# A change to a kernel

A Trainium2 kernel in raw Bass. Each change is traced through the code before it is run; then its result is given, and at the end why.

## The inputs

From the reference program:

~~~python
D_MODEL = 1024
BATCH = 1
SEQ = 256
DEPTH = 4
N_MIXERS = 3
EXPAND = 2
D_INNER = EXPAND * D_MODEL
CONF_KERNEL = 31
SHORT_KERNEL = 3
FOX_HEADS = 16
FOX_HEAD_DIM = D_INNER // FOX_HEADS
Q_BLOCK = 128
NORM_EPS = 1e-6
N_A = (DEPTH + 2) // 3
N_B = (DEPTH + 1) // 3
N_C = DEPTH // 3
DEPTH_2 = 1
HEAD_DIM = 64
REL_BUCKETS = 32
REL_MAX_DIST = 2048
A_HEADS = 8
A_IDX_HEADS = 4
A_IDX_DIM = 64
A_TOPK_MAX = 256
B_HEADS = 8
B_KV_HEADS = 2
B_GROUP = B_HEADS // B_KV_HEADS
B_CMP_LEN = 32
B_CMP_STRIDE = 16
B_SEL_LEN = 64
B_SEL_TOPK_MAX = 16
B_WINDOW = 512
B_Q_BLOCK = 64
C_GROUPS = ((128, 1), (512, 4), (2048, 16))
C_HEADS_PER_GROUP = 4
C_HEADS = C_HEADS_PER_GROUP * len(C_GROUPS)
C_PAD = 2048
REL_HEADS = A_HEADS + B_HEADS + C_HEADS
D_FF = ((8 * D_MODEL + 3 * 256 - 1) // (3 * 256)) * 256
IN_TOTAL = sum(IN_SIZES)
_gather_rows = jax.vmap(lambda a, i: a[i])
_drawn_inputs = setup_inputs
def setup_inputs(seed=0):
    out = dict(first_inputs(seed))
    for name, value in second_inputs(seed + 1).items():
        if name != "x":
            out[name + "_2"] = value
    return out
def setup_inputs(seed=0):
    import zlib
    import numpy as np
    out = dict(_drawn_inputs(seed))
    spreads = {}
    factors = {'a_conv_b': 3.17,
     'a_ln_b': 5.69,
     'b_q_norm': 3.242,
     'b_k_norm': 3.532,
     'qk_norm_g_2': 2.785}
    for name, (base, spread) in spreads.items():
        noise = np.random.default_rng([zlib.crc32(name.encode()), seed]).standard_normal(out[name].shape)
        drawn = base * np.exp(spread * noise) if base else spread * noise
        out[name] = jnp.asarray(drawn.astype(out[name].dtype))
    for name, factor in factors.items():
        out[name] = (out[name] * factor).astype(out[name].dtype)
    return out
~~~

## The kernel

This version passes the check below. Parts that the changes do not touch are left out, as marked.

~~~python
from contextlib import ExitStack
import numpy as np
import concourse.bass as bass
from concourse import mybir
F32 = mybir.dt.float32
F32R = mybir.dt.float32r
ALU = mybir.AluOpType
ACT = mybir.ActivationFunctionType
AX = mybir.AxisListType.X
P = 128
S = 256
TB = S // P
D = 1024
KD = D // P
E = 2048
KE = E // P
NEG = -1e30
EPS = 1e-6
# ... lines 19 to 24 stand in the diff
HD = 64
TOPK = 64
A_H, IDX_H, B_H, B_G, C_H, C_SLOTS, C_GROUPS = 8, 4, 8, 2, 12, 4, ((128, 1), (512, 4), (2048, 16))
# ... lines 28 to 78 left out
def program(nc, t, out):
    ctx = ExitStack()
    with ctx:
# ... lines 82 to 95 left out
        sqb = sb("sqb", KD * S)[:, :].rearrange("p (k t) -> p k t", t=S)
        xhl = sb("xhl", 2 * KD * S, dt=F32R)[:, :].rearrange("p (k s t) -> p k s t", s=2, t=S)
        xh, xl = xhl[:, :, 0, :], xhl[:, :, 1, :]
# ... lines 99 to 114 left out
        vb_flat = sb("vb", TB * E)
# ... lines 116 to 121 left out
        def mixt(i):
            if i < 8:
                return sqb[:, i:i + 2, :]
# ... lines 125 to 129 left out
        convw = sb("convw", 2 * TAPS * KE)
        taps = convw[:, :].rearrange("p (j k c) -> p j k c", j=2, k=TAPS)
# ... lines 132 to 140 left out
        UPW = TAPS - 1 + S
# ... lines 142 to 185 left out
        xh_done = sem("xh_done")
# ... lines 187 to 204 left out
        xn_done = sem("xn_done")
# ... lines 206 to 209 left out
        def wait(eng, s, value):
            if value > 0:
                eng.wait_ge(s, value)
# ... lines 213 to 217 left out
        def unit_in(w, segments, dve=False, plain=False):
            parts, at = [], 0
            for c0, n in segments:
                parts.append((KD, at, n, w[:, c0:c0 + n].rearrange("(k p) n -> p k n", p=P)))
                at += n
            units.append((at, parts))
            cut(len(units) - 1, True, dve, plain)
            return len(units) - 1
        def unit_block(w, nk, c0, dve=True):
            wd = UNIT // nk
            units.append((wd, [(nk, 0, wd, w[:, c0:c0 + wd].rearrange("(k p) n -> p k n", p=P))]))
            cut(len(units) - 1, True, dve, cols_of=wd // 2)
            return len(units) - 1
        def unit_rows(w, k0, nk, c0, width, per, dve=True):
            src = w[k0 * P:(k0 + nk) * P, c0:c0 + width].rearrange("(k p) n -> p k n", p=P)
            units.append((width, [(nk, 0, width, src)]))
# ... lines 234 to 244 left out
        def cut(u, by_columns, dve, plain=False, rows_of=None, cols_of=P):
            first_half.append(len(halves))
# ... lines 247 to 253 left out
            for i, (ap, k, n) in enumerate(pieces):
                halves.append((u, ap, k, n, dve == ALL or (dve and len(halves) % 2 == 0)))
                if not plain:
                    splits.append(len(halves) - 1)
                n_hi.append(len(splits))
        def hs(u):
            return range(first_half[u], first_half[u + 1] if u + 1 < len(first_half) else len(halves))
        def last(u):
            return hs(u)[-1]
        def is_split(h):
            return n_hi[h] > (n_hi[h - 1] if h else 0)
        def ahead(u):
            q = n_hi[last(u)] - is_split(last(u)) + HALVES - 1
            plain = [v for v in range(u, len(units)) if not is_split(last(v))][:1]
            hs_ = [h for h in splits[:q + 1] if not plain or halves[h][0] < plain[0] + RING]
            return hs_[-1] if hs_ else -1
# ... lines 270 to 274 left out
        def landed(eng, u):
            before = sum(len(units[v][1]) for v in range(u % RING, u + 1, RING))
            eng.wait_ge(unit_loaded[u % RING], 16 * (before - (u % RING == 0)))
        def n_dve(h):
            return sum(halves[i][4] for i in splits[:n_hi[h]])
# ... lines 280 to 286 left out
        def hi_to(act, h_last):
            while hi_at[0] <= min(h_last, len(halves) - 1):
                h = hi_at[0]
                hi_at[0] += 1
                if not is_split(h):
                    continue
                u, src, k, n, _ = halves[h]
                landed(act, u)
                q = n_hi[h] - 1
                if q >= HALVES:
                    act.wait_ge(half_done, splits[q - HALVES] + 1)
                nc.scalar.copy(piece(whi, h)[:, :, 0:n], src).then_inc(hi_done, 1)
        def lo_to(eng, engine, at, mine, done, h_last):
            while at[0] <= min(h_last, len(halves) - 1):
                h = at[0]
                u, src, k, n, dve = halves[h]
                if is_split(h) and dve == mine:
                    eng.wait_ge(hi_done, n_hi[h])
                    engine.tensor_tensor(piece(wlo, h)[:, :, 0:n], src, piece(whi, h)[:, :, 0:n].bitcast(F32),
# ... lines 306 to 309 left out
        def lo_pool_to(pool, h_last):
            lo_to(pool, nc.gpsimd, pool_at, False, lo_pool, h_last)
        groups = []
        def group(free):
            groups.append(free)
            return len(groups) - 1
        def take_bank(pe, g):
            if g >= 2:
                wait(pe, *groups[g - 2])
            return bank[g % 2]
        NPH = 6
        def plan_out(w, nk, dve="all", late="all"):
            return [(kb, g, unit_in(w[kb * D:(kb + 1) * D, :], [(2 * g * P, 2 * P)], late if kb else dve))
# ... lines 323 to 325 left out
        u_done, sg_done, sz_done = sem("u_done"), sem("sg_done"), sem("sz_done")
        tmp_done, tap_done, conv_done = sem("tmp_done"), sem("tap_done"), sem("conv_done")
# ... lines 328 to 332 left out
        def plan_conf(ph, j):
            w = t["a_w_in"][j]
            n = {"ph": ph, "j": j}
            n["vg"], n["z"] = [], []
            def z_group(i):
# ... lines 338 to 344 stand in the diff
                z_group(i)
            n["out"] = plan_out(t["a_w_out"][j], KE)
            return n
# ... lines 348 to 351 left out
        def evicted(kind, h):
            return (f_ev, 2 * FOX_PAIRS.index((kind, h // 4)) + 2)
        def plan_fox(ph):
            w = t["b_w_in"][0]
            n = {"ph": ph}
            n["f"] = unit_in(w, [(4 * E, FH)], ALL)
            n["qk"] = [[unit_rows(w, 2 * i, 2, (G % 2) * E + G // 2 * 8 * P, 8 * P, 1) for i in range(4)] for G in range(4)]
            n["slots"] = []
            for s, (kind, i) in enumerate(FOX_PAIRS):
                c0 = (3 if kind == "z" else 2) * E + i * 4 * P
# ... lines 362 to 366 left out
        def plan_short(ph):
            w = t["c_w_in"][0]
            n = {"ph": ph, "uc": [], "bz": []}
            for c in range(KE):
                n["uc"].append((group((c_cu, c + 1)), unit_in(w, [(c * P, P), (2 * E + c * P, P)], ALL)))
                n["bz"].append((group((y_raw, 32 + c + 1)), unit_in(w, [(E + c * P, P), (3 * E + c * P, P)], ALL)))
# ... lines 373 to 380 left out
        def plan_mixers(ph):
# ... lines 382 to 394 left out
            for i, (kind, segments) in enumerate(order):
                u = (unit_rows(w, 0, KD, segments[0][0], 2 * P, 4, False) if i in NAT_SPLIT
                     else unit_in(w, segments, i < 6 and ALL, plain=(kind == "nat")))
                n["in"].append((kind, group((m_ev, i + 1) if i < 4 else (m_raw, i - 3)), u))
            n["mix"] = [(group((m_mix, 8 * i + 2 * d + 2)), unit_in(w, [(OFF_MIX + br * D + d * 2 * P, 2 * P)], ALL if br == 0 else True))
                        for i, br in enumerate((2, 1, 0)) for d in range(4)]
            n["br"] = []
            for name, nk, y0, l0 in (("c", 2, 8, (12, 13)), ("b", 4, 10, (14, 15, 20, 21)), ("a", 4, 14, (8, 9, 10, 11))):
# ... lines 403 to 406 left out
                for d in range(4):
                    n["br"].append((at[d // per], d % per * 2 * P, d % per == per - 1, list(zip(ys, l0))))
# ... lines 409 to 412 left out
        def plan_ffn(ph):
            w = t["w_ffn_in_2"][0]
            n = {"ph": ph}
            n["gu"] = [(group((y_raw, 64 + i + 1)), unit_in(w, [(i * P, P), (FF + i * P, P)], ALL)) for i in range(KF)]
# ... lines 417 to 426 left out
        def rms_square(act, ph, g):
            act.wait_ge(x_done, 4 * ph + g + 1)
            nc.scalar.activation(sqb[:, 2 * g:2 * g + 2, :], xT[:, 2 * g:2 * g + 2, :], ACT.Square).then_inc(sq_done, 1)
        sq_folded = sem("sq_folded")
        def rms_fold(dve, ph, i):
            dve.wait_ge(sq_done, 4 * ph + i + 2)
# ... lines 433 to 439 stand in the diff
            act.wait_ge(x_done, 4 * ph + g + 1)
            for k in (2 * g, 2 * g + 1):
                nc.scalar.activation(xh[:, k, :], xT[:, k, :], ACT.Identity, scale=norm_g(GAIN[ph], k)).then_inc(rh_done, 1)
        def raw_low(dve, ph, g):
            for k in (2 * g, 2 * g + 1):
                dve.wait_ge(rh_done, KD * RAW.index(ph) + k + 1)
                nc.vector.scalar_tensor_tensor(xl[:, k, :], xT[:, k, :], norm_g(GAIN[ph], k), xh[:, k, :].bitcast(F32),
# ... lines 447 to 498 left out
        def first_norm_act(act):
            nc.scalar.activation(x_warm, eps, ACT.Sqrt)
            for i in range(2):
                act.wait_ge(x_loaded[i], 16)
                nc.scalar.activation(sqb[:, 2 * i:2 * i + 2, :].rearrange("p k t -> p (k t)"), xnat[:, 0, halves_of(i)], ACT.Square,
# ... lines 504 to 511 left out
        def first_norm_dve(dve):
            for i in range(2):
                dve.wait_ge(x_loaded[i], 16)
                at = xnat[:, 1, halves_of(i)]
                nc.vector.scalar_tensor_tensor(sqb[:, 4 + 2 * i:6 + 2 * i, :].rearrange("p k t -> p (k t)"), at, 1.0, at, ALU.mult, ALU.mult,
# ... lines 517 to 527 left out
            for k in range(KD):
                if k == 0:
                    dve.wait_ge(rstd_spread, 1)
                elif k % 2 == 0:
                    dve.wait_ge(x_done, k // 2 + 1)
                nc.vector.scalar_tensor_tensor(sqb[:, k, :], xT[:, k, :], norm_g(GAIN[0], k), bank[7][:, 0:S], ALU.mult, ALU.mult)\
# ... lines 534 to 558 left out
        def between_halves(pe):
# ... lines 560 to 564 left out
            act.wait_ge(ss_done, ph + 1)
            nc.scalar.activation(std[:, 0:S], rms_bank[ph][:, 0:S], ACT.Sqrt, scale=1.0 / D, bias=eps).then_inc(std_done, 1)
        def norm_high(act, ph, g, u):
# ... lines 568 to 581 stand in the diff
            for k in (0, 1, 6, 7):
                if k == 6:
                    pe.wait_ge(sq_done, 4 * ph + k // 2 + 1)
                mm = nc.tensor.matmul(rms_bank[ph][:, 0:S], ones, sqb[:, k, :], start=(k == 0), stop=(k == 7))
# ... lines 586 to 590 left out
        def norm_dve_all(dve, ph, ks=range(KD)):
            for k in ks:
                nc.vector.scalar_tensor_tensor(sqb[:, k, :], xT[:, k, :], norm_g(GAIN[ph], k), rr[:, 0:S],
                                               ALU.mult, ALU.mult).then_inc(xr_done, 1)
        def raw_scale(dve, ph, i, g, u, to):
            group_done(dve, u)
# ... lines 597 to 600 left out
        def proj_raw(pe, g, u, ph, opens=False, ends=False):
            b = f_bank if g is None else take_bank(pe, g)
            for a, h in enumerate(hs(u)):
# ... lines 604 to 606 left out
                for k in range(KD):
                    if opens and a == 0:
                        pe.wait_ge(rl_done, KD * RAW.index(ph) + k + 1)
                    nc.tensor.matmul(o, wh[:, k, :], xh[:, k, :], start=(k == 0), stop=False)
                    nc.tensor.matmul(o, wh[:, k, :], xl[:, k, :], start=False, stop=False)
                    mm = nc.tensor.matmul(o, wl[:, k, :], xh[:, k, :], start=False, stop=(k == KD - 1))
                    if ends and h == last(u) and k in (1, 3, 5):
# ... lines 614 to 624 left out
        def proj_T(pe, g, u, first=False, ph=0, at=None, at_k=None, between=None):
            b = at if at is not None else take_bank(pe, g)
            for a, h in enumerate(hs(u)):
                o = b[:, a * S:(a + 1) * S]
                if is_split(h):
                    split_ready(pe, h)
                    wh, wl = piece(whi, h), piece(wlo, h)
                elif (u, a) == (0, 0):
                    pe.wait_ge(first_landed, 16)
                else:
                    landed(pe, u)
                for k in range(KD):
                    if first and a == 0 and is_split(h):
                        pe.wait_ge(xn_done, 4 * RESPLIT.index(ph) + k // 2 + 1)
                    elif first and a == 0:
                        pe.wait_ge(xr_done, KD * ph + k + 1)
                    if not is_split(h):
                        mm = nc.tensor.matmul(o, halves[h][1][:, k, :], sqb[:, k, :], start=(k == 0), stop=(k == KD - 1))
                        if at_k and (a, k) in at_k:
                            at_k[a, k]()
                        continue
                    nc.tensor.matmul(o, wh[:, k, :], xh[:, k, :], start=(k == 0), stop=False)
                    nc.tensor.matmul(o, wh[:, k, :], xl[:, k, :], start=False, stop=False)
                    mm = nc.tensor.matmul(o, wl[:, k, :], xh[:, k, :], start=False, stop=(k == KD - 1))
                mm.then_inc(half_done, 1)
                if between and a == 0:
                    between(pe)
        def wide_banks(m):
            return (bank[2], bank[3]) if m % 2 == 0 else (bank[0], bank[1])
        def proj_wide(pe, m, u, first=False, ph=0):
            for o, h in zip(wide_banks(m), hs(u)):
                split_ready(pe, h)
                wh, wl = piece(whi, h), piece(wlo, h)
                for k in range(KD):
                    if first and h == hs(u)[0]:
                        pe.wait_ge(xn_done, 4 * RESPLIT.index(ph) + k // 2 + 1)
# ... lines 661 to 671 left out
        def proj_N(pe, g, u):
# ... lines 673 to 675 left out
            for tb in range(TB):
                for k in range(KD):
                    mm = nc.tensor.matmul(b[:, tb * S:tb * S + w], sqb[:, k, tb * P:(tb + 1) * P], raw(u, KD)[:, k, :],
                                          start=(k == 0), stop=(k == KD - 1))
            mm.then_inc(half_done, len(hs(u)))
        def proj_N_split(pe, g, u):
            b = take_bank(pe, g)
            for a, h in enumerate(hs(u)):
                split_ready(pe, h)
                wh, wl = piece(whi, h), piece(wlo, h)
                for tb in range(TB):
                    o, ts = b[:, tb * S:(tb + 1) * S], slice(tb * P, (tb + 1) * P)
                    for k in range(4):
                        first, end = a == 0 and k == 0 and tb == 0, a == 1 and k == 3
                        nc.tensor.matmul(o, xh[:, 4 * a + k, ts], wh[:, k, :], start=first, stop=False, skip_group_check=True)
                        nc.tensor.matmul(o, xh[:, 4 * a + k, ts], wl[:, k, :], start=False, stop=False, skip_group_check=True)
                        mm = nc.tensor.matmul(o, xl[:, 4 * a + k, ts], wh[:, k, :], start=False, stop=end, skip_group_check=True)
# ... lines 693 to 698 left out
        def out_unit(pe, n, i, hi, lo, nk, ready, base):
            kb, g, u = n["out"][i]
            b = out_bank(n, g)
            if i == 0 and n.get("by_k"):
                for k in range(KD):
                    pe.wait_ge(ready, base + k + 1)
                    for a, h in enumerate(hs(u)):
# ... lines 706 to 714 left out
            for a, h in enumerate(hs(u)):
# ... lines 716 to 718 left out
                for k in range(KD):
# ... lines 720 to 722 left out
                    first, end = kk == 0 and a == 0, kk == nk - 1
                    nc.tensor.matmul(o, wh[:, k, :], hi[:, kk, :], start=first, stop=False, skip_group_check=True)
# ... lines 725 to 727 left out
        def out_pe_ffn(pe, n):
            for d in range(2):
                for k0, u in n["out"][d]:
                    for i, h in enumerate(hs(u)):
# ... lines 732 to 747 left out
        def group_done(eng, u):
            eng.wait_ge(half_done, last(u) + 1)
        def act_ahead(act, u):
            hi_to(act, ahead(u))
        def dve_ahead(dve, u):
            lo_dve_to(dve, ahead(u))
        def out_act(act, n):
            end = n["out"][-1][0]
            for kb, g, u in n["out"]:
# ... lines 757 to 760 left out
                act_ahead(act, u)
        def out_dve(dve, n):
            end = n["out"][-1][0]
            for kb, g, u in n["out"]:
                if kb < end or g < 3:
                    dve_ahead(dve, u)
                if kb == end:
# ... lines 768 to 771 left out
                    group_done(dve, u)
# ... lines 773 to 778 left out
        def out_act_ffn(act, n):
            for us in n["out"]:
                for _, u in us:
                    act_ahead(act, u)
        def out_dve_ffn(dve, n):
            for d in range(2):
                for _, u in n["out"][d]:
                    dve_ahead(dve, u)
                for tb in range(TB):
                    if tb == 0:
                        dve.wait_ge(nat_done, d + 1)
                    else:
                        group_done(dve, n["out"][d][-1][1])
# ... lines 792 to 796 left out
        def y_slot(eng, m):
            wait(eng, y_split, m - 2)
# ... lines 799 to 808 left out
        OUT_BESIDE = {8: 0, 13: 1}
        TILE_GROUPS = [(0,), (1,), (2,)] + [(c, c + 1) for c in range(3, KE - 1, 2)] + [(KE - 1,)]
        SIGMOIDS = {0: (1,), 1: (2,), 2: (3, 4)} | {c: (c + 2,) for c in range(3, KE - 2)}
# ... lines 812 to 817 stand in the diff
        l_negm, l_msq, l_var, l_rstd = (small[:, 212 + 2 * i:214 + 2 * i] for i in range(4))
        l_warm = small[:, 220:221]
        l_diag = [tmp[:, 2 * i:2 * i + 2, :].rearrange("p r w -> p (r w)")[:, 0:S] for i in range(2)]
# ... lines 821 to 823 left out
        def conf_z(act, n, i):
            u = n["z"][i][1]
            group_done(act, u)
            nc.scalar.activation(zb[:, 2 * i:2 * i + 2, :], z_bank(n, i)[:, :].rearrange("p (a t) -> p a t", t=S),
                                 ACT.Silu).then_inc(sz_done, 1)
        def conf_act(act, n):
# ... lines 830 to 832 left out
            else:
                rms_act(act, n["ph"])
            def sigmoid(c):
# ... lines 836 to 849 stand in the diff
                if j == 0 and c == 2:
                    tables_copy(act, (2, 3))
            def square(c):
                act.wait_ge(conv_done, j * KE + c + 1)
                wait(act, sqm_done, j * (KE // 2) + (c - 3) // 2 + 1 if c >= 3 else 0)
                nc.scalar.activation(csq[:, c % 3, :], yb[:, c, :], ACT.Square).then_inc(sqd_done, 1)
# ... lines 856 to 862 stand in the diff
                        if c == KE - 2:
                            conf_z(act, n, 1)
                    if i == 2 * TAPS_POOL // 3:
                        for s in SIGMOIDS.get(c, ())[1:]:
# ... lines 867 to 874 stand in the diff
                    nc.scalar.activation(tmp[:, m % 4, :], src, ACT.Identity, scale=taps[:, j, k, c:c + 1],
                                         bias=bias).then_inc(tmp_done, 1)
# ... lines 877 to 891 left out
            for c in range(KE + 2):
                if c >= 2:
                    y_high(act, n["y0"] + c - 2, y_hi[:, c - 2, :])
                if c >= KE:
                    continue
                if c in Z_BESIDE:
                    conf_z(act, n, Z_BESIDE[c])
                if c in OUT_BESIDE:
                    hi_to(act, last(n["out"][OUT_BESIDE[c]][2]))
# ... lines 901 to 909 left out
                act.dma_start(skew[h0:h0 + nh, :, :], src).then_inc(skew_written, 16)
        def conf_pool(pool, n):
# ... lines 912 to 921 stand in the diff
                        if c < 5:
                            pool.wait_ge(raw_done, 3 * j + c - 1)
                        else:
                            pool.wait_ge(conv_done, j * KE + c - 1)
                    if i >= 4:
                        pool.wait_ge(tap_done, first + (1 if i == 4 else 4 if i == 5 else i - 1))
# ... lines 928 to 935 stand in the diff
                pool.wait_ge(act_done, j * KE + c + 1)
                wait(pool, sz_done, j * 8 + c // 2 + 1)
                nc.gpsimd.tensor_tensor(y_slot(pool, n["y0"] + c), yb[:, c, :], zb[:, c, :], ALU.mult).then_inc(y_raw, 1)
            lo_pool_to(pool, last(n["out"][-1][2]))
        def conf_dve(dve, n):
# ... lines 941 to 943 left out
            for r in range(4):
                nc.vector.memset(up[:, r, 0:TAPS - 1], 0.0).then_inc(pad_done, 1)
# ... lines 946 to 948 left out
            else:
                rms_dve(dve, n["ph"])
                norm_dve_all(dve, n["ph"])
                g, u = n["vg"][0]
                raw_scale(dve, n["ph"], 0, g, u, bank[g % 2][:, :])
            def gated(c):
# ... lines 955 to 961 stand in the diff
            ended = {}
            def join(gi):
                cs = TILE_GROUPS[gi]
                for a, c in enumerate(cs):
# ... lines 966 to 968 left out
                    if len(cs) == 2:
                        nc.vector.tensor_tensor(yb[:, c, :], acc[gi % 2][:, a, :], accp[:, c % 2, 0, :], ALU.add).then_inc(done, 1)
                        continue
# ... lines 972 to 979 left out
            for gi, cs in enumerate(TILE_GROUPS):
                for c in cs:
                    dve.wait_ge(u_done, j * KE + c + 1)
# ... lines 983 to 986 left out
                to = acc[gi % 2]
                prev = [None, None]
# ... lines 989 to 994 stand in the diff
                            shifted(2)
                    if pair and i == 16 and cs[0] + 3 < KE:
# ... lines 997 to 1000 left out
                        gated(c + 1)
                    if c == 2 and i == 7:
# ... lines 1003 to 1008 stand in the diff
                        ins = nc.vector.scalar_tensor_tensor(to[:, a, :], src, w, shift, ALU.mult, ALU.add)
                    elif prev[a] is None:
# ... lines 1011 to 1030 left out
            chain(dve, nc.vector.tensor_scalar(l_negm, l_sums[:, :, 0], -1.0 / E, None, ALU.mult))
            chain(dve, nc.vector.tensor_tensor(l_msq, l_negm, l_negm, ALU.mult))
            nc.vector.scalar_tensor_tensor(l_var, l_sums[:, :, 1], 1.0 / E, l_msq, ALU.mult, ALU.subtract).then_inc(var_done, 1)
# ... lines 1034 to 1049 left out
            for q in range(KE // 2 + 2):
# ... lines 1051 to 1055 left out
                for c in (2 * q - 1, 2 * q):
                    if c in OUT_BESIDE:
                        lo_dve_to(dve, last(n["out"][OUT_BESIDE[c]][2]))
# ... lines 1059 to 1062 left out
        def conf_pe(pe, n):
# ... lines 1064 to 1078 left out
                pe.wait_ge(stat_diag, 4 * j + 2 * i + 2)
                nc.tensor.matmul(bank[3 - i][:, 0:S], ones, l_diag[i], start=True, stop=True).then_inc(stat_spread, 1)
            for c in range(KE):
# ... lines 1082 to 1088 stand in the diff
                    tables(pe, (2 * c - 2, 2 * c - 1))
                if j == 0 and c == 3:
# ... lines 1091 to 1096 left out
                if c in Z_BEHIND:
                    i = Z_BEHIND[c]
                    wait(pe, sz_done, j * 8 + i if i else 0)
                    proj_T(pe, *n["z"][i], at=z_bank(n, i))
            proj_T(pe, *n["z"][2])
            pair_sums(5)
            pe.wait_ge(shift_done, j + 1)
            proj_T(pe, *n["z"][3], at=z_bank(n, 3))
            pe.wait_ge(sz_done, j * 8 + 2)
            proj_T(pe, *n["z"][4], at=z_bank(n, 4), at_k={(1, 1): lambda: pair_sums(6)})
            proj_T(pe, *n["z"][5], at_k={(0, 2): lambda: pair_sums(7), (0, 7): stats_turned, (1, 3): lambda: spread(0), (1, 6): lambda: spread(1)})
            proj_T(pe, *n["z"][6])
            proj_T(pe, *n["z"][7])
            out_pe(pe, n, y_hi, y_lo, KE, y_split, n["y0"])
        class Jobs:
            def __init__(self, name, jobs, o_done, o_base=0, tr_banks=(4, 5), o_banks=(6, 7), paired=False, slots=None):
                self.jobs, self.tr_banks, self.o_banks, self.paired = jobs, tr_banks, o_banks, paired
                self.slots = slots or [Lb[:, i, :] for i in range(6)]
                self.first = [sum(len(x["parts"]) for x in jobs[:i]) for i in range(len(jobs) + 1)]
# ... lines 1116 to 1118 left out
                self.n_laid = [2 * sum(1 for x in jobs[:i] for part in x["parts"] if "lay" in part) for i in range(len(jobs) + 1)]
# ... lines 1120 to 1132 left out
            def summed(self, p):
                if not self.paired or p < 0:
                    return p + 1
                j = max(i for i in range(len(self.jobs)) if self.first[i] <= p)
                j0 = j - self.jobs[j]["half"]
                return self.first[j0] + 2 * (p - self.first[j]) + self.jobs[j]["half"] + 1
# ... lines 1139 to 1141 left out
        def qk_pe(pe, A, j, ready=None):
# ... lines 1143 to 1145 left out
            for i, part in enumerate(job["parts"]):
                p = A.first[j] + i
                wait(pe, A.ttr_done, 2 * (p - 1))
# ... lines 1149 to 1157 left out
        def lay_dve(dve, A, j):
            for i, part in enumerate(A.jobs[j]["parts"]):
                p = A.first[j] + i
                if "lay" in part:
                    wait(dve, A.tr_done, p - 5)
                    for tb, (c0, c1) in enumerate(BLOCKS):
                        part["lay"](A.slot(p)[:, c0:c1], tb).then_inc(A.bias_laid, 1)
        def scores_dve(dve, A, j):
            job = A.jobs[j]
            r = j % 3
            for i, part in enumerate(job["parts"]):
                p = A.first[j] + i
# ... lines 1170 to 1172 left out
                else:
                    wait(dve, A.tr_done, p - 5)
# ... lines 1175 to 1179 left out
            dve.wait_ge(A.ttr_done, 2 * A.first[j + 1])
# ... lines 1181 to 1191 left out
        def qk_pair_pe(pe, A, J, i):
# ... lines 1193 to 1197 left out
            wait(pe, A.ttr_done, 2 * (A.first[2 * J] + 2 * i))
# ... lines 1199 to 1214 left out
        def scores_pair_dve(dve, A, J, i):
            dve.wait_ge(A.s_ready, A.first[2 * J] + 2 * i + 2)
            wait(dve, A.nm_done, 2 * J)
            for a in range(2):
                j = 2 * J + a
                part = A.jobs[j]["parts"][i]
                p = A.first[j] + i
                wait(dve, A.tr_done, p + 1 - len(A.slots))
# ... lines 1223 to 1226 left out
        def max_pair_dve(dve, A, J):
            dve.wait_ge(A.ttr_done, 2 * A.first[2 * J + 2])
            for j in (2 * J, 2 * J + 1):
                max_dve(dve, A, j)
        def exps_act(act, A, j):
# ... lines 1232 to 1234 left out
            for i, part in enumerate(job["parts"]):
                p = A.first[j] + i
# ... lines 1237 to 1240 left out
        def norm_dve(dve, A, j):
# ... lines 1242 to 1244 left out
            dve.wait_ge(A.exp_done, 2 * A.first[j + 1])
# ... lines 1246 to 1254 left out
            for i, part in enumerate(job["parts"]):
                p = A.first[j] + i
# ... lines 1257 to 1260 left out
        def tr_pe(pe, A, j):
            for i, part in enumerate(A.jobs[j]["parts"]):
                p = A.first[j] + i
                pe.wait_ge(A.norm_done, 2 * p + 2)
                wait(pe, A.pt_copied, p + 1 - len(A.tr_banks))
# ... lines 1266 to 1273 left out
        def pt_act(act, A, j):
            for i, part in enumerate(A.jobs[j]["parts"]):
                p = A.first[j] + i
                act.wait_ge(A.tr_done, p + 1)
                wait(act, A.pv_done, A.summed(p - 6))
                rows_, w = (NCMP, S) if part.get("cmp") else (P, 3 * P)
                nc.scalar.copy(PT[0:rows_, p % 6, 0:w], A.tr_bank(p)[0:rows_, 0:w]).then_inc(A.pt_copied, 1)
        def pv_pe(pe, A, j):
# ... lines 1282 to 1285 left out
            if half == 0:
                wait(pe, A.o_done, A.o_base + tile - 1 if tile >= 2 else 0)
# ... lines 1288 to 1298 left out
        def pv_pair_pe(pe, A, j):
# ... lines 1300 to 1304 left out
            wait(pe, A.o_done, A.o_base + tile + 1 - len(A.o_banks))
            n = len(pair[0]["parts"])
            out = [A.o_bank(tile)[64 * a:64 * a + HD, :] for a in range(2)]
            for i in range(n):
                pe.wait_ge(A.pt_copied, A.first[j + 1] + i + 1)
# ... lines 1310 to 1339 left out
        for h in range(FH):
            part = {"q": qk[:, h, 0, :], "k": qk[:, h, 1, :], "lay": lambda at, tb, h=h: lay_forget(at, tb, h),
                    "v": lambda sblk, h=h: vb[:, sblk, h * P:(h + 1) * P]}
            fox_jobs.append({"parts": [part], "tile": h, "half": 0, "width": P, "waits": [(f_n, 4 * (h // 2) + 4)],
# ... lines 1344 to 1346 left out
        def tile_ready(eng, n, G, b):
            if b < 3:
                eng.wait_ge(f_bk, 3 * G + b + 1)
            else:
                group_done(eng, n["qk"][G][3])
# ... lines 1352 to 1360 left out
        def fox_act(act, n):
            act.wait_ge(skew_written, 64)
            rms_act(act, n["ph"])
            act_ahead(act, n["f"])
# ... lines 1365 to 1380 left out
            for G in range(4):
                for i, u in enumerate(n["qk"][G]):
                    act_ahead(act, u)
                    if (G, i) == (0, 0):
                        gates_log(act)
                    if G == 0 and i:
                        norm_high(act, n["ph"], i - 1, first_half[n["qk"][0][0]])
                    if (G, i) == (1, 0):
                        norm_high(act, n["ph"], 3, first_half[n["qk"][0][0]])
# ... lines 1390 to 1404 left out
                for b in range(4):
                    act.wait_ge(f_raw, 4 * G + b + 1)
                    wait(act, f_ss, 4 * G - 3 + b)
                    h = G // 2 * 8 + 2 * b
                    nc.scalar.activation(fsq[b].rearrange("p (r t) -> p r t", t=S), qk[:, h:h + 2, G % 2, :], ACT.Square).then_inc(f_sq, 1)
            def evict(j):
# ... lines 1411 to 1413 left out
                group_done(act, u)
# ... lines 1415 to 1420 left out
            act_ahead(act, n["slots"][0][4])
            root(1)
            high(1)
            hi_to(act, last(slot_unit(n, 0)))
            evict(-1)
            for j in range(FH + 1):
                hi_to(act, last(slot_unit(n, j + 1)))
# ... lines 1428 to 1435 left out
            hi_to(act, last(slot_unit(n, FH + 2)))
# ... lines 1437 to 1439 left out
        def fox_dve(dve, n):
            rms_dve(dve, n["ph"])
            dve_ahead(dve, n["f"])
            group_done(dve, n["f"])
# ... lines 1444 to 1460 left out
            for G in range(4):
                for i, u in enumerate(n["qk"][G]):
# ... lines 1463 to 1471 left out
                    if G == 0 and 1 <= i < 3:
                        norm_low(dve, n["ph"], i - 1)
                    if (G, i) == (1, 0):
                        norm_low(dve, n["ph"], 2)
                        norm_low(dve, n["ph"], 3)
# ... lines 1477 to 1494 left out
            lo_dve_to(dve, last(slot_unit(n, 0)))
# ... lines 1496 to 1498 left out
            for j in range(FH + 3):
# ... lines 1500 to 1503 left out
                if j <= FH + 1:
                    lo_dve_to(dve, last(slot_unit(n, j + 1)))
# ... lines 1506 to 1517 left out
        def fox_pe(pe, n):
# ... lines 1519 to 1526 left out
            def triple(o, k, wh, wl, first):
                nc.tensor.matmul(o, wh, xh[:, k, :], start=first, stop=False, skip_group_check=True)
                nc.tensor.matmul(o, wh, xl[:, k, :], start=False, stop=False, skip_group_check=True)
                return nc.tensor.matmul(o, wl, xh[:, k, :], start=False, stop=(k == KD - 1), skip_group_check=True)
            def qk_half(G, k, h):
                split_ready(pe, h)
                wh, wl = piece(whi, h), piece(wlo, h)
                for b in range(4):
                    if k == 0 and G == 0 and b == 3:
                        pe.wait_ge(std_done, n["ph"] + 1)
# ... lines 1537 to 1543 stand in the diff
                    if k == KD - 1 and b < 3:
                        mm.then_inc(f_bk, 1)
                mm.then_inc(half_done, 1)
# ... lines 1547 to 1554 left out
            def v_half(k0, h):
                split_ready(pe, h)
                wh, wl = piece(whi, h), piece(wlo, h)
                for kk in range(2):
                    k = k0 + kk
                    for tb in range(TB):
# ... lines 1561 to 1563 left out
                        mm = nc.tensor.matmul(o, xl[:, k, ts], wh[:, kk, :], start=False, stop=(k == KD - 1))
                mm.then_inc(half_done, 1)
            def slot_half(j, hh):
# ... lines 1567 to 1572 left out
                (z_half if kind == "z" else v_half)(4 * a + 2 * hh, hs(u)[hh])
            def spread(s):
                if s in (0, 8):
                    pe.wait_ge(f_lo, 2 * (s // 8) + 2)
                if s < 8:
                    wait(pe, f_n, 2 * s - 2)
# ... lines 1579 to 1582 left out
            for G in range(4):
                for k in range(KD):
                    qk_half(G, k, hs(n["qk"][G][k // 2])[k % 2])
# ... lines 1586 to 1639 left out
        def short_copy(act, n, kind, c):
            m = wide_at(kind, c)
            group_done(act, n[kind][c][1])
# ... lines 1643 to 1647 left out
        def short_act(act, n):
            rms_act(act, n["ph"])
            for c in range(KE):
                g, u = n["uc"][c]
                if c == 1:
                    for i in range(4):
                        norm_high(act, n["ph"], i, u)
                act_ahead(act, u)
# ... lines 1656 to 1658 left out
                act_ahead(act, u)
# ... lines 1660 to 1666 left out
                wait(act, y_raw, n["y0"] + c - 1 if c >= 2 else 0)
# ... lines 1668 to 1674 left out
        def short_dve(dve, n):
# ... lines 1676 to 1678 left out
            for c in range(KE):
                g, u = n["uc"][c]
                if c == 1:
                    for i in range(4):
                        norm_low(dve, n["ph"], i)
# ... lines 1684 to 1717 left out
        def short_pe(pe, n):
# ... lines 1719 to 1721 left out
            for c in range(1, KE):
                for kind in ("uc", "bz") if c > 1 else ("bz",):
# ... lines 1724 to 1726 left out
                    elif m >= 2:
# ... lines 1728 to 1814 left out
        def mix_copy(act, n, f, a):
            u = n["mix"][f][1]
            act.wait_ge(half_done, hs(u)[a] + 1)
# ... lines 1818 to 1827 left out
        def o_low(dve, j):
            ts = LO_AT.get(j, ())
            if ts:
                dve.wait_ge(oh_done, list(LO_AT).index(j) + 1)
# ... lines 1832 to 1834 left out
        def mix_half(pe, n, f, a, ks=range(KD)):
# ... lines 1836 to 1838 left out
            if ks[0] == 0:
                if f == 0:
                    wait(pe, *groups[g - 2 + a])
# ... lines 1842 to 1851 left out
        def mixers_act(act, n):
# ... lines 1853 to 1859 left out
            def index_relu(i):
                for m in range(2 * (i - 5), 2 * (i - 4)):
                    act.wait_ge(i_s, m + 1)
                    wait(act, i_a, m - 3)
# ... lines 1864 to 1866 left out
            def square_heads(src):
                q = count[0]
                wait(act, m_ss, q - 3)
# ... lines 1870 to 1989 left out
        def mixers_dve(dve, n):
# ... lines 1991 to 2047 left out
            for r in range(TOPK // 8):
                for tb in range(TB):
                    at = isc[:, 0:P] if tb == 0 else isc[:, P:3 * P]
                    wait(dve, i_top, done[tb])
# ... lines 2052 to 2054 left out
                for tb in range(TB):
                    at = isc[:, 0:P] if tb == 0 else isc[:, P:3 * P]
                    wait(dve, i_top, done[tb])
# ... lines 2058 to 2095 left out
            for J in range(NPAIR + 2):
# ... lines 2097 to 2117 left out
                if J >= 2:
                    tile = J - 2
                    dve.wait_ge(AM.pv_done, AM.first[2 * J - 2])
# ... lines 2121 to 2149 left out
        def mixers_pe(pe, n):
# ... lines 2151 to 2155 left out
            def spreads(i):
                for m in SPREAD.get(i, ()):
# ... lines 2158 to 2160 left out
                    wait(pe, m_n, m - 3)
# ... lines 2162 to 2166 left out
            for i, (kind, g, u) in enumerate(n["in"]):
# ... lines 2168 to 2187 left out
                if 4 <= i < 8:
                    if i == 4:
                        pe.wait_ge(m_ev, 2)
                    for m in range(2 * (i - 4), 2 * (i - 3)):
                        tb, h = divmod(m, IDX_H)
                        wait(pe, i_r, m - 1)
# ... lines 2194 to 2274 left out
        def ffn_act(act, n):
            rms_act(act, n["ph"])
            for i, (g, u) in enumerate(n["gu"]):
# ... lines 2278 to 2293 left out
                wait(act, y_raw, n["y0"] + i - 1 if i >= 2 else 0)
# ... lines 2295 to 2344 left out
        def _(sp):
# ... lines 2346 to 2374 left out
            for u, (_, parts) in enumerate(units):
                if u >= RING:
                    h = last(u - RING)
                    if is_split(h):
                        sp.wait_ge(hi_done, n_hi[h])
                        wait(sp, lo_dve, n_dve(h))
                        wait(sp, lo_pool, n_hi[h] - n_dve(h))
# ... lines 2382 to 2453 left out
~~~

## The check

Each version is built for the chip and then run in the instruction-level simulator with its race detector on. The run must end, and the outputs must be finite and agree with the reference within bounds. A version can fail by a data race, a semaphore race, a deadlock, NaN or inf, wrong values, a read of memory that it has not written, or a refusal by the build. The simulator fills memory that was never written with NaN and refuses most reads of bytes that still belong to an earlier tile.

## Change 1, to the kernel above

~~~diff
--- before.py
+++ after.py
@@ -19,6 +19,8 @@
 TAPS = 31
 TAPS_DVE = 20
 TAPS_POOL = TAPS - TAPS_DVE
+VG_SPLIT = (5, 8, 10, 13)
+ONE_MORE = (3, 4, 6, 7, 9, 11, 12, 14)
 SHORT = 3
 FH = 16
 FD = E // FH
@@ -338,7 +340,7 @@
                 free = group((sz_done, j * 8 + i + 1)) if i in (2, 5, 6, 7) else None
                 n["z"].append((free, unit_in(w, [(2 * E + i * 2 * P, 2 * P)], plain=True)))
             for c in range(KE):
-                n["vg"].append((group((u_done, j * KE + c + 1)), unit_in(w, [(c * P, P), (E + c * P, P)], True, plain=(ph == 0 or c > 0))))
+                n["vg"].append((group((u_done, j * KE + c + 1)), unit_in(w, [(c * P, P), (E + c * P, P)], c == 0, plain=(c not in VG_SPLIT and (ph == 0 or c > 0)))))
                 if c in (10, 14):
                     z_group((10, 14).index(c))
             for i in range(2, 8):
@@ -433,7 +435,7 @@
             wait(dve, sq_folded, 2 * ph - 1 if i else 0)
             nc.vector.tensor_tensor(sqb[:, 0:2, :], sqb[:, 0:2, :], sqb[:, 2 * i + 2:2 * i + 4, :], ALU.add).then_inc(sq_folded, 1)
         RAW = (1, 2, 3, 4, 5)
-        RESPLIT = (1, 2, 4, 5)
+        RESPLIT = (0, 1, 2, 3, 4, 5)
         RAW_USED = {2: 0, 4: 3, 5: 6}
         RAW_EV = {1: 0, 2: 1, 3: 4, 5: 5}
         def raw_high(act, ph, g):
@@ -568,14 +570,18 @@
             act.wait_ge(xr_done, KD * ph + 2 * g + 2)
             if ph == 1:
                 act.wait_ge(half_done, u + 2 * g + 2)
+            elif ph == 3:
+                group_done(act, u)
+            elif ph == 0:
+                pass
             elif g < 3:
                 act.wait_ge(raw_used, RAW_USED[ph] + g + 1)
             else:
                 group_done(act, u)
             nc.scalar.copy(xh[:, 2 * g:2 * g + 2, :], sqb[:, 2 * g:2 * g + 2, :]).then_inc(xh_done, 1)
-        def norm_low(dve, ph, g):
+        def norm_low(dve, ph, g, engine=nc.vector):
             dve.wait_ge(xh_done, 4 * RESPLIT.index(ph) + g + 1)
-            nc.vector.tensor_tensor(xl[:, 2 * g:2 * g + 2, :], sqb[:, 2 * g:2 * g + 2, :],
+            engine.tensor_tensor(xl[:, 2 * g:2 * g + 2, :], sqb[:, 2 * g:2 * g + 2, :],
                                     xh[:, 2 * g:2 * g + 2, :].bitcast(F32), ALU.subtract).then_inc(xn_done, 1)
         def rms_pe(pe, ph):
             pe.wait_ge(sq_folded, 2 * ph)
@@ -812,6 +818,10 @@
         SQUARES = {3: (0,), 4: (1, 2)} | {c: (c - 2,) for c in range(5, KE)}
         SUMS = {8: (0,), 10: (1,), 11: (2,), 13: (3,), KE - 1: (4,)}
         Z_BEHIND = {10: 0, 14: 1}
+        def taps_pool(c):
+            return TAPS_POOL + (c in ONE_MORE)
+        def taps_ahead(j, c):
+            return sum(taps_pool(i % KE) for i in range(j * KE + c))
         one_column = cst[:, C_E1 + 15:C_E1 + 47]
         x_sums = rr[:, 0:S]
         l_sums = small[:, 208:212].rearrange("p (b s) -> p b s", b=TB)
@@ -836,14 +846,19 @@
                 if c == 12:
                     conf_z(act, n, 0)
                 g, u = n["vg"][c]
-                act_ahead(act, u)
                 if j == 1 and c == 0:
+                    act_ahead(act, u)
                     raw_wait(act, n["ph"], 0)
                 else:
                     group_done(act, u)
                 if c >= 2:
                     act.wait_ge(u_done, j * KE + c - 1)
                 nc.scalar.activation(csg[:, c % 2, :], bank[g % 2][:, S:2 * S], ACT.Sigmoid).then_inc(sg_done, 1)
+                if c + 2 < KE:
+                    hi_to(act, last(n["vg"][c + 2][1]))
+                if 1 <= c < 3:
+                    for r in (2 * c - 2, 2 * c - 1):
+                        norm_high(act, n["ph"], r, n["vg"][0][1])
                 if j == 0 and c == 1:
                     late_rows_copy(act)
                     tables_copy(act, (0, 1))
@@ -856,7 +871,7 @@
             sigmoid(0)
             for c in range(KE):
                 act.wait_ge(u_done, j * KE + c + 1)
-                for i in range(TAPS_POOL):
+                for i in range(taps_pool(c)):
                     if i == TAPS_POOL // 3:
                         for s in SIGMOIDS.get(c, ())[0:1]:
                             sigmoid(s)
@@ -867,8 +882,8 @@
                             sigmoid(s)
                         for s in SQUARES.get(c, ()):
                             square(s)
-                    k = TAPS_DVE + i
-                    m = (j * KE + c) * TAPS_POOL + i
+                    k = TAPS - taps_pool(c) + i
+                    m = taps_ahead(j, c) + i
                     wait(act, tap_done, m - 3)
                     src = up[:, c % 4, k:k + S]
                     bias = cols[:, ROWB + j * KE + c:ROWB + j * KE + c + 1] if i == 0 else 0.0
@@ -912,10 +927,10 @@
             j = n["j"]
             lo_pool_to(pool, last(n["vg"][0][1]))
             for c in range(KE):
-                first = (j * KE + c) * TAPS_POOL
-                for i in range(2, TAPS_POOL):
-                    if i == TAPS_POOL // 2 and c + 1 < KE:
-                        lo_pool_to(pool, ahead(n["vg"][c + 1][1]))
+                first = taps_ahead(j, c)
+                for i in range(2, taps_pool(c)):
+                    if i in (6, 9) and 2 <= c < KE - 4:
+                        lo_pool_to(pool, hs(n["vg"][5 if c == 2 else c + 4][1])[0 if i == 6 else 1])
                     to = accp[:, c % 2, i % 2, :]
                     pool.wait_ge(tmp_done, first + i + 1)
                     if i == 2 and c >= 2:
@@ -928,8 +943,11 @@
                     a = tmp[:, (first + i - 2) % 4, :] if i < 4 else to
                     nc.gpsimd.tensor_tensor(to, a, tmp[:, (first + i) % 4, :], ALU.add)\
                         .then_inc(tap_done, 3 if i == 3 else 1)
-                pool.wait_ge(tap_done, first + TAPS_POOL)
+                pool.wait_ge(tap_done, first + taps_pool(c))
                 nc.gpsimd.tensor_tensor(accp[:, c % 2, 0, :], accp[:, c % 2, 0, :], accp[:, c % 2, 1, :], ALU.add).then_inc(pool_sum, 1)
+                if c < 2:
+                    for r in (2 * c, 2 * c + 1):
+                        norm_low(pool, n["ph"], r, nc.gpsimd)
             for c in range(KE):
                 if c in OUT_BESIDE:
                     lo_pool_to(pool, last(n["out"][OUT_BESIDE[c]][2]))
@@ -955,7 +973,7 @@
                 g, u = n["vg"][c]
                 dve.wait_ge(sg_done, j * KE + c + 1)
                 if c >= 4:
-                    wait(dve, tmp_done, (j * KE + c - 3) * TAPS_POOL)
+                    wait(dve, tmp_done, taps_ahead(j, c - 3))
                 nc.vector.tensor_tensor(up[:, c % 4, TAPS - 1:UPW], bank[g % 2][:, 0:S], csg[:, c % 2, :],
                                         ALU.mult).then_inc(u_done, 1)
                 dve_ahead(dve, u)
@@ -989,6 +1007,7 @@
                 for i in range(TAPS_DVE * len(cs)):
                     a = i % 2
                     k, c = (i // 2, cs[a]) if pair else (i, cs[0])
+                    left_out = k >= TAPS - taps_pool(c)
                     if pair and i == 12:
                         join(gi - 1)
                         if c == 3:
@@ -1003,6 +1022,8 @@
                         gated(3)
                     if c == KE - 1 and i == 8:
                         join(gi - 1)
+                    if left_out:
+                        continue
                     src = up[:, c % 4, k:k + S]
                     w = taps[:, j, k, c:c + 1]
                     if prev[a] is None and c >= 3 and (pair or a == 1):
@@ -1082,7 +1103,7 @@
                 if j == 1 and c == 0:
                     proj_raw(pe, *n["vg"][c], n["ph"], True)
                 else:
-                    proj_T(pe, *n["vg"][c], c == j, n["ph"], between=between_halves if (j, c) == (0, 0) else None)
+                    proj_T(pe, *n["vg"][c], c in (j, VG_SPLIT[0]), n["ph"], between=between_halves if (j, c) == (0, 0) else None)
                 if j == 0 and c == 1:
                     late_rows(pe)
                 if j == 0 and 1 <= c < 3:
@@ -1537,7 +1558,7 @@
                     if k == 0 and G >= 1:
                         pe.wait_ge(f_raw, 4 * G - 3 + b)
                     if G == 1 and b == 0:
-                        pe.wait_ge(xn_done, k // 2 + 1)
+                        pe.wait_ge(xn_done, 4 * RESPLIT.index(n["ph"]) + k // 2 + 1)
                     for r in range(2):
                         c = (2 * b + r) * P
                         mm = triple(bank[b][:, r * S:(r + 1) * S], k, wh[:, 0, c:c + P], wl[:, 0, c:c + P], k == 0 and r == 0)
~~~

### Trace

1. Hunks in order.
 - Constants `VG_SPLIT`, `ONE_MORE`.
 - `plan_conf`: vg units 5, 8, 10, 13 become split; the DVE share of the low halves stays only for c == 0.
 - `RESPLIT` gains 0 and 3, moving every `xh_done`/`xn_done` index.
 - `norm_high`: branches for ph 3 and ph 0. `norm_low`: an engine argument.
 - `taps_pool`, `taps_ahead`: 11 or 12 taps per tile.
 - `sigmoid`: `act_ahead` gives way to `hi_to(vg[c+2])`; `norm_high` added at c = 1, 2.
 - Act tap loop: bounds, `k`, `m` (`tmp`, `tmp_done`, `tap_done`).
 - `conf_pool`: bounds, low halves at i = 6 and 9, `norm_low` on GpSimd for c < 2.
 - `gated`: `tmp_done` count. DVE taps: `left_out`.
 - `conf_pe`: `first` also at c = 5. `fox_pe`: indexed `xn_done`.

2. Tap coverage. For c = 3, `taps_pool` = 12, so Act uses `k = 31 - 12 + i`, 19..30. DVE runs k 0..19 but skips `k >= 19`. Total 31, each once. For c = 5, Act takes 20..30 and DVE 0..19. The reach 30 + 256 = 286 = UPW. Bias enters at i == 0 in both. The single tiles 0, 1, 2, 15 are not in `ONE_MORE`, so skipping touches only pairs, at i = 38 or 39. The hooks visible before `if left_out: continue` sit at i = 7, 8, 12, 16 and still run. Lines 1011 to 1030, which record the end of each chain, are left out; whether they key on the last i cannot be seen.

3. Does `tap_done` still match? Pool increments 1 at i = 2, 3 at i = 3, then 1 each through n-1: 1 + 3 + (n-4) = n. With n = 12 the tile adds 12, equal to the step of `taps_ahead`. Tile 3 starts at 33, tile 4 at 45, tile 5 at 57; j = 1 starts at 16*11 + 8 = 184. The final fold waits `first + taps_pool(c)`, 45 for tile 3, after both accumulators are written. Inside, i = 11 waits first + 10, which is the value after i = 9, the previous writer of the same `to`.

4. `tmp` slots: Act writes `m % 4`, Pool reads `(first + i) % 4` with `first = taps_ahead(j, c)`, the same base. Act waits `m - 3`. At tile 4, m = 45 waits 42, meaning tile 3's i = 8 was consumed, and slot 41 % 4 = 1 is exactly that one. At i = 5 the wait is first + 2, met only when i = 3 lifts the count to first + 4, the reader of tap 1. No overwrite is early.

5. `gated(c)` overwrites `up[:, c % 4]` after `tmp_done >= taps_ahead(j, c - 3)`. c = 7 gives tiles 0..3: 33 + 12 = 45, all Act reads of tile 3 included. c = 15, j = 1 covers tiles through c = 11 of that pass. The old product is replaced correctly. Other uses of `TAPS_POOL` in omitted lines cannot be checked; the visible 3 and 7 in Act are only positions.

6. Is `xh` ready and safe? In ph 0, sigmoid(1) copies g = 0, 1 and sigmoid(2) copies g = 2, 3, each behind `xr_done`, increments of DVE per k. No printed PE read of `xh` precedes this in ph 0, since vg[0] is plain there. In ph 3 vg[0] is split and `proj_raw` reads `xh` and `xl`; `group_done(act, u)` with u = vg[0] waits for both halves before `xh` is overwritten. `xl` is overwritten only after `xh_done`, so it inherits that order. Whether an omitted tensor shares the `xhl` bytes during ph 0 is not printed.

7. `norm_low` on GpSimd: both inputs and output are SBUF, so the rule against PSUM is not touched; subtract into an F32R tile is the operation `lo_to` already gives to `nc.gpsimd`. The Trainium skill page on GPSIMD warns that consecutive Pool instructions do not synchronise the cores; here each core reads its own partitions of data from Act and DVE, with `xh_done` waited. The values: ph 0 waits 1..4, ph 3 waits 13..16, after phases 0 to 2 gave 12.

8. Could Pool block Act? Tile 0: sigmoid(1) is emitted by Act before tap i = 3, so both copies are issued before Pool ends tile 0. Tile 1 holds sigmoid(2) likewise. Before those copies, Act's tap waits never reach past taps Pool can do before its `norm_low`. For ph 3 the copies need vg[0], already projected. No cycle.

9. Low halves of the new split units. Act issues hi for vg[5] in sigmoid(3), at i = 3 of tile 2; Pool asks for them at i = 6 and 9 of tile 2. vg[8]: sigmoid(6), tile 4; Pool at c = 4 takes `vg[8]`. vg[10]: sigmoid(8), tile 6, Pool c = 6. vg[13]: sigmoid(11), tile 9, Pool c = 9. The hi always precedes by program position. PE's vg[5] needs the low halves finished in tile 2, while tile 2 itself asks Act only for sigmoid(4), which needs vg[4], ahead of vg[5] on PE. sigmoid(5) falls in tile 3. No cycle.

10. Does landing vg[c+2] block? `hi_to` in sigmoid(c) runs after `group_done(vg[c])`; the units between for c = 3, 6, 8, 11 are consecutive, the z units falling after vg[10] and vg[14]. With a ring of two or more, the slot needs at most vg[c], finished. `RING` and `HALVES` are not shown. One further place: `ahead` of a unit just before ph 3 has limit `plain[0] + RING` with plain vg[1]; only a ring of at least 5, with enough halves, would let Act reach vg[5] before ph 3 opens. That stays unresolved by printed lines.

11. PE side. `c in (j, VG_SPLIT[0])`: j = 0 gives c = 0 (plain, `xr_done`) and c = 5 (split, `xn_done` 1..4). j = 1 gives c = 1 with `xr_done` and c = 5 with 13..16. Units 8, 10, 13 follow in PE order, so all of `xl` is present. The `xn_done` producers alternate, Pool for ph 0, DVE for ph 1 and 2, Pool for ph 3; each phase's four are waited by PE before a later phase can start. Fox had a bare `k // 2 + 1`; with ph 1 now at index 1 it waits 5..8, matching. A bare count in omitted mixer lines cannot be excluded.

12. Later overwrite: `raw_high` of the next phase writes `xh` only after `x_done`, which follows the PE output products behind vg[13]. The same holds for `xl` through `rh_done`. Skipping `act_ahead` near vg[15] loses no output hi halves: `OUT_BESIDE`, at c = 8 and 13, still issues those of `n["out"]` 0 and 1.

13. Weighing: no printed line yields a fault. The riskiest new access is the ph 3 overwrite of `xh`/`xl` while `proj_raw` may read them, closed by `elif ph == 3: group_done(act, u)`. Remaining doubt lies in omitted lines: chain ends on DVE, the ring size, aliasing of `xhl`. The forecast is a pass.

Verdict before the run: it passes the check (chance of passing: 73 in 100).

### Result

The version passed the check. It also gave the right result on a Trainium2 chip.

## Why change 1 passed

A near version failed with a data race:

~~~text
RaceCondition: Single-core race (core 0)
READ(xhl_52) without proper synchronization with prior op WRITE(xhl_52) which is DVE instruction #470, but this READ is only synchronized with DVE instructions through #469.
Prior Instruction I-13150 : DVE TensorTensor wait:S[xh_done]>=7 out=[dt.float32r@xhl_52_set+2304:[[4096, 128], [512, 2], [1, 256]]] in=[dt.float32@sqb_51_set+1024:[[2048, 128], [1, 512]], dt.float32@xhl_52_set+2048:[[4096, 128], [512, 2], [1, 256]]] op=AluOpType.subtract  update:S[xn_done]++1
[cut]
~~~

From that version to this one:

~~~diff
--- before.py
+++ after.py
@@ -1559,5 +1559,5 @@
                         pe.wait_ge(f_raw, 4 * G - 3 + b)
                     if G == 1 and b == 0:
-                        pe.wait_ge(xn_done, k // 2 + 1)
+                        pe.wait_ge(xn_done, 4 * RESPLIT.index(n["ph"]) + k // 2 + 1)
                     for r in range(2):
                         c = (2 * b + r) * P
~~~

The easiest place to break was fox, not the conformer tiles. `RESPLIT = (0, 1, 2, 3, 4, 5)` moves phase 1 from index 0 to index 1, so every wait on `xn_done` that assumed index 0 becomes too weak. In the kernel before the change, the bare `pe.wait_ge(xn_done, k // 2 + 1)` was right, because phase 1 stood first and its counts were 1 to 4.

Phase 0 now supplies 1 to 4 itself. The near version kept the bare wait, which those old increments already met. Its message names the DVE subtract waiting `xh_done>=7`, which is 4 * 1 + 2 + 1: phase 1, g = 2. It writes at element 2304 = 4 * 512 + 256, the low half of k = 4. The reader's operand is cut off; it is likely the `xl[:, k, :]` matmul of `triple` in group G = 1. There k = 4 waited for 3, where 7 is needed.

The line `pe.wait_ge(xn_done, 4 * RESPLIT.index(n["ph"]) + k // 2 + 1)` waits 5 to 8 and so orders the read after the write. The deciding rule comes from the code and the message: a cumulative count must include the earlier producers. The near version on a chip: not run.

The trace in hindsight. The forecast was right. Step 11 decided it: fox's wait becomes 5..8, past the four increments of phase 0.

One step is false. Step 9 says "tile 2 itself asks Act only for sigmoid(4)"; `SIGMOIDS` gives tile 2 `(3, 4)`, so sigmoid(3) is asked too. Both come before vg[5] on PE, so its conclusion stands. Step 13 ranked the phase 3 overwrite as riskiest, while the near run broke at step 11's line.

Steps 2, 10 and 12 leaned on left-out lines: chain ends, ring size, and the order behind `x_done`. The pass settles the doubts over chain ends, ring reach, `xhl` aliasing and a bare mixer count for this simulated build; the right result was also seen on the chip.

To carry over. When a phase is inserted at the front of a list whose index sets cumulative semaphore counts, find every wait on those semaphores, including bare constants in other phases that were right only because their phase had index 0.
